# A change to a kernel

A Trainium2 kernel in raw Bass. Each change is traced through the code before it is run; then its result is given, and at the end why.

## The inputs

From the reference program:

~~~python
D_MODEL = 1024
BATCH = 1
SEQ = 512
DEPTH = 2
CHUNK = 64
HEAD_DIM = 64
GROUP_WIDTH = D_MODEL // 4
N_HEADS = GROUP_WIDTH // HEAD_DIM
ROPE_THETA = 10000.0
NEG_INF = -1e30
A_PREV_CHUNKS = 8
REL_CLIP = 128
MLA_NOPE_DIM = HEAD_DIM
MLA_ROPE_DIM = HEAD_DIM // 2
MLA_V_DIM = HEAD_DIM
MLA_Q_RANK = 192
MLA_KV_RANK = 128
Q_BLOCK = 128
SWA_WINDOW = 128
SWA_PREV_CHUNKS = SWA_WINDOW // CHUNK
SWA_KV_HEADS = 2
MEM_LEN = 256
MEM_HEADS = 4
SPLIT_WIDTHS = (
    GROUP_WIDTH, GROUP_WIDTH, GROUP_WIDTH, GROUP_WIDTH,
    MLA_Q_RANK, MLA_KV_RANK, MLA_ROPE_DIM, GROUP_WIDTH,
    GROUP_WIDTH, SWA_KV_HEADS * HEAD_DIM, SWA_KV_HEADS * HEAD_DIM, GROUP_WIDTH,
    GROUP_WIDTH, GROUP_WIDTH,
)
PROJ_WIDTH = sum(SPLIT_WIDTHS)
MIX_WIDTH = D_MODEL
FOURIER_WIDTH = MIX_WIDTH // 2
N_HEADS_2 = (MIX_WIDTH - FOURIER_WIDTH) // HEAD_DIM
N_KV_HEADS = 2
KV_GROUP = N_HEADS_2 // N_KV_HEADS
WINDOW = 128
BLOCK = 128
D_FF = 2816
CONV_WIDTH = 3
EPS = 1e-6
def setup_inputs(seed=0):
    out = dict(first_inputs(seed))
    for name, value in second_inputs(seed + 1).items():
        if name != "x":
            out[name + "_2"] = value
    return out
def setup_inputs(seed=0):
    import zlib
    import numpy as np
    out = dict(_drawn_inputs(seed))
    spreads = {}
    factors = {'rel_bias': 5.623,
     'mla_q_norm': 8.0,
     'w_uq': 2.736,
     'mla_kv_norm': 8.0,
     'swa_sinks': 8.0,
     'norm1_2': 3.302,
     'b_fourier_2': 3.193,
     'q_norm_2': 7.105,
     'k_norm_2': 7.786,
     'sink_2': 8.0,
     'g_fourier_out_2': 6.106,
     'g_attn_out_2': 5.27,
     'norm2_2': 5.481,
     'conv_b_2': 5.363}
    for name, (base, spread) in spreads.items():
        noise = np.random.default_rng([zlib.crc32(name.encode()), seed]).standard_normal(out[name].shape)
        drawn = base * np.exp(spread * noise) if base else spread * noise
        out[name] = __import__('jax').numpy.asarray(drawn.astype(out[name].dtype))
    for name, factor in factors.items():
        out[name] = (out[name] * factor).astype(out[name].dtype)
    return out
~~~

## The kernel

This version passes the check below. Parts that the changes do not touch are left out, as marked.

~~~python
from contextlib import ExitStack
import numpy as np
import concourse.bass as bass
from concourse import mybir
ALU = mybir.AluOpType
ACT = mybir.ActivationFunctionType
AX = mybir.AxisListType
F32 = mybir.dt.float32
F32R = mybir.dt.float32r
I32 = mybir.dt.int32
P = 128
DEPTH = 2
TOK = 512
DM = 1024
KD = DM // P
TT = TOK // P
HD = 64
MEM = 256
FT = 22
HALVES = ((0, 12), (12, 10))
# ... lines 21 to 26 stand in the diff
NEG = -1e30
RING = 4
# ... lines 29 to 35 stand in the diff
    return 2 * k if l == 0 and k < 2 else l * B1_CHUNKS + 2 + k
def b2_chunk(l, k):
# ... lines 38 to 51 stand in the diff
                segs.append((c, early, UP_WIDTH, "up", l * FT, True, PIECES))
            segs.append((c + early, nf - early, UP_WIDTH, "up", l * FT + f0 + early, True, 1))
            segs.append((c + nf, KD, nf * P, f"down{n}", l * KD, True, 1))
# ... lines 55 to 58 left out
AHEAD = 12
CHUNK_CQ, CHUNK_CV, CHUNK_U, CHUNK_CG, CHUNK_BG = 8, 9, 10, 11, 12
# ... lines 61 to 73 stand in the diff
        units += [[], [], [], [("w", l, t)]]
    units += [[("lat_ms", l)]] + [[], [], [], [("w", l, "cq0")]]
    units += [[("lat_q", l), ("lat_kv", l)], [("rot", l, "ck"), ("rot", l, "kr")]] + [[], [], [], [("w", l, "cq1")]]
# ... lines 77 to 87 left out
def ring_plan():
    plan, uses, at = {}, [0] * 8, [0]
    def take(*names, banks=range(RING)):
        for name in names:
            b = banks[at[0] % len(banks)]
            plan[name] = (len(plan), b, uses[b])
            uses[b] += 1
            at[0] += 1
# ... lines 96 to 144 left out
    cols, at = {}, 0
    def add(name, n):
        nonlocal at
        cols[name] = (at, n)
# ... lines 149 to 179 left out
def build(nc, dram, out):
# ... lines 181 to 183 left out
    with ctx:
        base = -(-nc.sbuf_base // 64) * 64
        at = [base]
        def place(name, shape, dt, offset=None):
            size = int(np.prod(shape[1:])) * 4
            where = at[0] if offset is None else offset
            if offset is None:
                at[0] += -(-size // 32) * 32
            return nc.alloc_sbuf_tensor_at(name, shape, dt, offset=where)
        w_hi = place("w_hi", [P, 2, SLOT], F32R)
        w_stage = place("w_stage", [P, 2, SLOT], F32)
        w_lo = place("w_lo", [P, 2, SLOT], F32R)
# ... lines 196 to 199 left out
        probs = place("probs", [P, 3, TOK], F32)
# ... lines 201 to 222 left out
        rtok = place("rtok", [P, 8], F32)
        one_row = place("one_row", [P, 2], F32)
        union = at[0]
        km = place("km", [P, 2, MEM], F32, union)
        vm = place("vm", [P, 2, MEM], F32, union + 2048)
        o1 = [union + 4096]
        def place1(name, shape, dt=F32):
            t = place(name, shape, dt, o1[0])
            o1[0] += int(np.prod(shape[1:])) * 4
            return t
# ... lines 233 to 241 left out
        lat_h = place("lat_h", [P, 3, TOK], F32R, union + 4096)
        lat_l = place("lat_l", [P, 3, TOK], F32R, union + 4096 + 3 * TOK * 4)
        o1[0] = union
# ... lines 245 to 264 stand in the diff
        banks = [ctx.enter_context(nc.psum_tensor(f"ring{i}", [P, 512], F32)) for i in range(RING)]
        s_bank = [ctx.enter_context(nc.psum_tensor(f"scores{i}", [P, 512], F32)) for i in range(2)]
        o_bank = [ctx.enter_context(nc.psum_tensor(f"outs{i}", [P, 512], F32)) for i in range(2)]
        banks += s_bank + o_bank
        sems = {}
        def S(name):
            if name not in sems:
                sems[name] = ctx.enter_context(nc.semaphore(name))
            return sems[name]
        class Chain:
            def __init__(self, eng, name):
                self.eng, self.sem, self.n, self.i, self.per = eng, S(name), 0, None, 0
            def step(self, ins):
                self.n += 1
                ins.then_inc(self.sem, 1)
                self.eng.wait_ge(self.sem, self.n if self.i is None else self.i * self.per + self.n)
# ... lines 281 to 286 left out
        def bank(name):
            return banks[ring[name][1]]
        def wait_full(eng, name, i=None, per=0):
            v = ring[name][0] + 1
            eng.wait_ge(S("ring_full"), v if i is None else i * per + v)
        def freed(name):
            return S(f"ring_freed{ring[name][1]}")
        def wait_taken(eng, name, i=None, per=0):
            v = ring[name][2] + 1
            eng.wait_ge(freed(name), v if i is None else i * per + v)
# ... lines 297 to 300 left out
        def q_of(it):
            b, t, lo = it["branch"], it["pair"], 64 * it["par"]
            cols = slice(it["qt"] * P, it["qt"] * P + P)
# ... lines 304 to 306 left out
        def k_of(it, l):
            b, t, lo, cols = it["branch"], it["pair"], 64 * it["par"], slice(it["k0"] * P, (it["k0"] + it["nb"]) * P)
# ... lines 309 to 342 left out
        def _(sp):
# ... lines 344 to 361 left out
        def _(pool):
            pool.wait_ge(S("one_row_set"), 1)
            def split(slot, chunk, row, use, width, kind, reuse, by_act, pieces):
                if not by_act:
                    pool.wait_ge(S(f"w_landed{slot}"), use(0) * 16 + 16)
                    if reuse:
                        pool.wait_ge(S("w_used"), chunk(-1))
                    for n in range(pieces):
                        cols = slice(n * width // pieces, (n + 1) * width // pieces)
                        ins = nc.gpsimd.tensor_tensor(w_hi[:, slot, cols], w_stage[:, slot, cols],
                                                      one_row[:, 0:1].to_broadcast([P, width // pieces]), ALU.mult)
# ... lines 373 to 384 stand in the diff
        def _(pe):
            used = [False]
            def begin_chunk(c):
                pe.wait_ge(S("w_split"), c + 1)
                used[0] = not isinstance(c, int) or c >= 1
            def mm(o, lhs, rhs, start, stop, last=False):
                ins = nc.tensor.matmul(o, lhs, rhs, start=start, stop=stop, skip_group_check=True)
                if last:
                    ins.then_inc(S("ring_full"), 1)
                elif used[0]:
                    ins.then_inc(S("w_used"), 1)
                    used[0] = False
                return ins
            def r3(o, lh, ll, rh, rl, start, stop, last=False):
                mm(o, ll, rh, start, False)
                mm(o, lh, rl, False, False)
                mm(o, lh, rh, False, stop, last)
            def acquire(name, i=None, per=0):
                v = ring[name][2]
                if v > 0:
                    pe.wait_ge(freed(name), v if i is None else i * per + v)
                return bank(name)
# ... lines 407 to 585 left out
            def u_tile(l, c, t, ch, halves=False):
                o = acquire(("u", l, t, ch))
                for k in range(KD):
                    if halves and k == KD // 2:
                        yield
                    r3(o[:, 0:256], xh[:, k, t * P:t * P + P], xl[:, k, t * P:t * P + P],
# ... lines 592 to 639 stand in the diff
                if t == 0:
                    begin_chunk(c)
# ... lines 642 to 651 left out
            for l in range(DEPTH):
# ... lines 653 to 661 left out
                c0 = b1_chunk(l, 2) - 2
                with pe.Fori(0, AHEAD // 4 - 1) as i:
                    for s in range(2, 4):
                        begin_chunk(i * 2 + (c0 + s))
                        for t in range(2):
                            proj(("w", l, W_IN_TILES[2 * s + t]), (c0 + s) % 2, t, i, 1)
                pe.wait_ge(S("const_loaded"), 16 * 7)
# ... lines 669 to 675 stand in the diff
                        for t in range(2):
                            o = acquire(("wout", l, 2 * s + t), i, 1)
                            for n, k in enumerate(OUT_ORDER):
# ... lines 679 to 696 left out
            for l in range(DEPTH):
                c0 = b2_chunk(l, 0)
# ... lines 699 to 714 left out
                for j in range(TT):
                    ins = nc.tensor.transpose(o[:, j * P:j * P + P], tmp[:, 3, j * P:j * P + P], ident[:, :])
# ... lines 717 to 719 left out
                for t in range(5):
                    x = head_sq(t)
                    for j in range(TT):
                        ins = nc.tensor.matmul(o[:, 8 * t + 2 * j:8 * t + 2 * j + 2], x[:, j * P:j * P + P], head_ones[:, :],
# ... lines 724 to 735 left out
                pe.wait_ge(S("head_inv"), l + 1)
                o = acquire(("k_bc", l))
                for j in range(TT):
                    for h in range(2):
                        ins = nc.tensor.matmul(o[h * HD:h * HD + HD, j * P:j * P + P], head_inv[:, 4, j, h:h + 1].to_broadcast([P, HD]),
                                               ident[:, :], start=True, stop=True, skip_group_check=True)
                ins.then_inc(S("ring_full"), 1)
                attention(PAIRS[DEPTH + l], l, 2, fourier(l, c0))
                mean(("mix_ms", l), 0, y_squares[0:1], after("y_sum", 3 * l + 2), last=False)
                mean(("mix_ms", l), 4, ya_squares[0:1], after("ya_sum", 3 * l + 2), first=False)
# ... lines 746 to 752 stand in the diff
                        for t in range(2):
                            name = ("wo", l, 2 * s + t)
                            o = acquire(name, i, 1)
                            for k in range(KD):
                                if s + t == 0:
                                    pe.wait_ge(S("mix_split"), KD * (DEPTH + l) + k + 1)
                                r3(o[:, :], wtile(w_hi, (c + s) % 2, k, t), wtile(w_lo, (c + s) % 2, k, t), mix_h[:, k, :], mix_l[:, k, :],
                                   k == 0, k == KD - 1, k == KD - 1)
                c = c0 + 13
                for h, (f0, nf) in enumerate(HALVES):
                    first = 0
                    if h == 0:
                        first = 2
                        begin_chunk(c)
# ... lines 767 to 794 left out
        def _(act):
# ... lines 796 to 798 left out
                act.dma_start(dst, src).then_inc(S(name), 16)
            for k in range(0, KD, 2):
# ... lines 801 to 813 stand in the diff
                act.wait_ge(S(f"x_loaded{k // 2}"), 16)
                A(xh[:, k, :], xt[:, k, :], ACT.Copy).then_inc(S("x_hi"), 1)
                if k == 1:
                    act.wait_ge(S("w_landed0"), 16)
                    A(w_hi[:, 0, 0:HALF_SLOT], w_stage[:, 0, 0:HALF_SLOT], ACT.Copy).then_inc(S("first_hi"), 1)
                if k == 3:
                    A(w_hi[:, 0, HALF_SLOT:SLOT], w_stage[:, 0, HALF_SLOT:SLOT], ACT.Copy).then_inc(S("w_hi_done"), 1)
            round_chunk(1)
            def split_memory(l):
                act.wait_ge(S("mem_loaded"), 16 * (l + 1))
                for k in range(KD):
                    A(mem_h[:, k, :], mem_f[:, k, :], ACT.Copy).then_inc(S("mem_hi"), 1)
            split_memory(0)
            def take_memory(l, half, t):
                name = (("mk", "mv")[half], l, t)
                wait_full(act, name)
                A((km, vm)[half][:, t, :], bank(name)[:, 0:MEM], ACT.Copy).then_inc(freed(name), 1)
# ... lines 831 to 835 left out
            def attention(pairs, l, block, take_sums, after_out, between):
                N = len(pairs)
                for t in range(N + 4):
# ... lines 839 to 841 left out
                    if t < N:
                        for it in pairs[t]:
# ... lines 844 to 847 left out
                            A(probs[:, n % 3, 0:w], s_bank[it["par"]][:, 0:w], ACT.Exp, bias=per_row(neg_max, it),
                              scale=1.0 if it["branch"] == "M" else -1.0, accum_out=per_row(row_sum, it)).then_inc(S("exp_done"), 1)
# ... lines 850 to 867 left out
            for l in range(DEPTH):
# ... lines 869 to 1017 left out
                else:
                    for k in range(KD):
                        A(g[:, k, :], xt[:, k, :], ACT.Square).then_inc(S("norm_sq"), 1)
            for l in range(DEPTH):
                def norm_std(name, n=4, scale=1.0):
                    wait_full(act, name)
                    A(stat[:, 0:n], bank(name)[:, 0:n], ACT.Sqrt, bias=V("eps6"), scale=scale).then_inc(freed(name), 1)
                norm_std(("ms", 2 * l))
                for t in range(5):
                    name = ("q", l, t) if t < 4 else ("k", l)
                    wait_full(act, name)
                    A(head_sq(t), bank(name)[:, :], ACT.Square).then_inc(S("head_sq"), 1)
                    if t in (1, 3):
                        round_chunk(b2_chunk(l, 2 + t // 2))
                name = ("tv2", l)
                wait_full(act, name)
                A(v2[:, :, :], bank(name)[:, :].rearrange("p (j c) -> p j c", j=TT), ACT.Copy).then_inc(freed(name), 1)
# ... lines 1035 to 1084 stand in the diff
                    A(ya_squares[k], g[:, 4 + k, :], ACT.Square).then_inc(S("ya_sq"), 1)
                def take_sums(it):
                    evac(("bc", it["o"]), g[:, 4 + it["tile"], :])
                attention(PAIRS[DEPTH + l], l, 2, take_sums, square_pair, fourier())
                norm_std(("mix_ms", l), 8, 2.0)
# ... lines 1090 to 1096 stand in the diff
                    A(xh[:, k, :], xt[:, k, :], ACT.Copy, scale=V((gain, gl), k)).then_inc(S("x_hi"), 1)
# ... lines 1098 to 1112 stand in the diff
                            f = FT * l + f0 + first + s
                            taps = i * 2 + (f0 + first + s)
                            for v, kind in enumerate(("gate", "val")):
                                act.wait_ge(S("normed"), i * 4 + (2 * f + v + 1))
                                A(g[:, 4 * s + 2 + v, :], bank((kind, l, f0 + first + s))[:, :], ACT.Identity, bias=convw[:, l, taps, 4 * v + 3:4 * v + 4],
                                  scale=convw[:, l, taps, 4 * v + 1:4 * v + 2]).then_inc(S("tap_done"), 1)
# ... lines 1119 to 1123 left out
                            A(act_h[:, i * 2 + (first + s), :], o_bank[s][:, :], ACT.Copy).then_inc(S("act_hi"), 1)
# ... lines 1125 to 1153 left out
        def _(dve):
# ... lines 1155 to 1412 left out
            for l in range(DEPTH):
# ... lines 1414 to 1420 left out
                def sum_squares(name, squares, k):
                    dve.wait_ge(S(f"{name}_sq"), 4 * l + k + 1)
                    if k >= 2:
                        dve.wait_ge(S(f"{name}_sum"), 3 * l + k - 1)
                    v.tensor_tensor(squares[0], squares[0], squares[k], ALU.add).then_inc(S(f"{name}_sum"), 1)
# ... lines 1426 to 1442 left out
                v.tensor_tensor(tmp[:, 3, :], bank(name)[:, :], tmp[:, 0, :], ALU.mult).then_inc(freed(name), 1)
# ... lines 1444 to 1447 left out
                v.tensor_tensor(head_inv[:, :, :, :], bank(name)[:, 0:40].rearrange("p (t j h) -> p t j h", t=5, j=TT), inv2,
                                ALU.mult).then_inc(freed(name), 1)
                wait_taken(dve, name)
                dve.sem_inc(S("head_ms"), 1)
                for t in range(5):
# ... lines 1453 to 1457 left out
                    if t == 2:
                        dve.wait_ge(S("head_std"), l + 1)
                        step(v.reciprocal(head_inv[:, :, :, :], head_inv[:, :, :, :]))
                        v.tensor_scalar(head_inv[:, 0:4, :, :], head_inv[:, 0:4, :, :], -1.0, None, ALU.mult).then_inc(S("head_inv"), 1)
                dve.wait_ge(S("rope2_done"), 5 * l + 5)
# ... lines 1463 to 1515 stand in the diff
                        wait_taken(dve, ("bc", it["o"]))
                        dve.wait_ge(S("pv_done"), it["n"] + 1)
                        v.tensor_tensor(g[:, 4 + k, :], o_bank[it["o"] % 2][:, :], g[:, 4 + k, :], ALU.mult).then_inc(S("out_taken"), 1)
# ... lines 1519 to 1522 left out
                v.reciprocal(rtok[:, :], stat[:, :]).then_inc(S("mix_inv"), 1)
# ... lines 1524 to 1528 left out
                dve.sem_inc(freed(("yf_bc", l)), 1)
                dve.sem_inc(freed(("ya_bc", l)), 1)
                mix_lo(KD - 2)
                mix_lo(KD - 1)
                def add_residual(name, k):
                    wait_full(dve, name)
                    v.tensor_tensor(xt[:, k, :], xt[:, k, :], bank(name)[:, :], ALU.add).then_inc(freed(name), 1)
# ... lines 1536 to 1584 left out
def tiles_of(w):
    return np.ascontiguousarray(w.reshape(w.shape[0] // P, P, w.shape[1]).transpose(1, 0, 2))
def padded(a):
    a = a.reshape(P, -1)
    return np.concatenate([a, np.zeros((P, SLOT - a.shape[1]), np.float32)], 1)
def head_cols(heads, first=0):
    return np.concatenate([np.arange(first + h * HD, first + h * HD + HD) for h in heads])
def layouts(i):
# ... lines 1593 to 1595 left out
    mixed = []
    mem_kv = lambda l, half: padded(tiles_of(x["w_mem_kv"][l][:, half * 256:half * 256 + 256]))
    c_order = [0, 2, 1, 3]
    for l in range(DEPTH):
        w = x["w_in"][l]
        cols = {}
        for name, first in (("aq", 0), ("ak", 256), ("av", 512), ("ag", 768), ("bg", 1376), ("mq", 2400), ("mg", 2656)):
            for t in range(2):
                cols[f"{name}{t}"] = w[:, first + t * P:first + t * P + P]
        for name, first in (("cq", 1632), ("cg", 2144)):
# ... lines 1606 to 1623 left out
        rows = np.concatenate([np.arange(512), head_cols(c_order, 512), np.arange(768, 1024)])
# ... lines 1625 to 1627 left out
    w_order = [0, 4, 1, 5, 2, 6, 3, 7]
    s = np.arange(TOK)
# ... lines 1630 to 1636 stand in the diff
        for k in range(2):
# ... lines 1638 to 1646 stand in the diff
    f["mixed"] = np.stack(mixed)
    up = x["w_up_2"].reshape(DEPTH, KD, P, 2, FT, P)
# ... lines 1649 to 1678 left out
    cols, n = vector_columns()
# ... lines 1680 to 1695 left out
        put(("bf", l), by_tile(x["b_fourier_2"][l]))
# ... lines 1697 to 1717 left out
~~~

## The check

Each version is built for the chip and then run in the instruction-level simulator with its race detector on. The run must end, and the outputs must be finite and agree with the reference within bounds. A version can fail by a data race, a semaphore race, a deadlock, NaN or inf, wrong values, a read of memory that it has not written, or a refusal by the build. The simulator fills memory that was never written with NaN and refuses most reads of bytes that still belong to an earlier tile. The race detector takes semaphore waits and drains, with what follows from them, as order. Queue order serves between TensorE's matmuls and transposes, except in the row-tile case below; on another engine it does not order a compute instruction's write after an earlier compute instruction's read, whatever the distance. It also counts as data races, when nothing orders them, two engines on one PSUM bank and 32-partition quadrant, reads included; two matmuls from different row tiles of one tiling mode into one bank and quadrant; and two Pool instructions in which different Q7 cores both read or both write the same 16 partitions, the cores being counted from each operand's start partition. A wait on an engine's compute instruction covers its earlier compute instructions. Most reads of SBUF or PSUM bytes last written under another tensor's name are refused, padding included.

## Change 1, to the kernel above

~~~diff
--- before.py
+++ after.py
@@ -21,6 +21,9 @@
 BIAS_ROW = 640
 SEQF = 258
 SLOT = 2 * 2 * 516
+FOLDED = 256
+SIN_COLS, EDGE_ROW = 2 * SEQF, 2 * SEQF + 2 * FOLDED
+FOLD_COLS = 2 * TOK
 UP_WIDTH = 2 * KD * P
 HALF_SLOT = KD * P
 ALPHA = (2.0 * DEPTH) ** 0.25
@@ -29,7 +32,7 @@
 PIECES = 8
 SCALE_B = float((HD + HD // 2) ** -0.5)
 B1_CHUNKS = 19
-B2_FIRST, B2_CHUNKS = DEPTH * B1_CHUNKS, 13 + 12 + 8 + 10 + 8
+B2_FIRST, B2_CHUNKS = DEPTH * B1_CHUNKS, 12 + 12 + 8 + 10 + 8
 def mem_chunk(l, half):
     return 2 * half + 1 if l == 0 else l * B1_CHUNKS + half
 def b1_chunk(l, k):
@@ -38,14 +41,17 @@
     return B2_FIRST + l * B2_CHUNKS + k
 def segments():
     marks = [(0, True, 1), (b1_chunk(0, AHEAD // 2), True, PIECES), (b1_chunk(1, 0), True, 1),
-             (b1_chunk(1, AHEAD // 2), True, PIECES), (b2_chunk(0, 0), False, PIECES), (b2_chunk(0, 2), True, PIECES), (b2_chunk(0, 13), None, 0)]
+             (b1_chunk(1, AHEAD // 2), True, PIECES), (b2_chunk(0, 0), False, PIECES), (b2_chunk(0, 2), True, PIECES),
+             (b2_chunk(0, 7), "fold", PIECES), (b2_chunk(0, 8), True, PIECES), (b2_chunk(0, 12), None, 0)]
     segs = [(c, end - c, SLOT, "mixed", c, by_act, pieces) for (c, by_act, pieces), (end, _, _) in zip(marks, marks[1:])]
     for l in range(DEPTH):
         if l:
-            row = b2_chunk(0, 13) + 13 * (l - 1)
+            row = b2_chunk(0, 12) + 12 * (l - 1)
             segs.append((b2_chunk(l, 0), 2, SLOT, "mixed", row, True, 1))
-            segs.append((b2_chunk(l, 2), 11, SLOT, "mixed", row + 2, True, PIECES))
-        c = b2_chunk(l, 13)
+            segs.append((b2_chunk(l, 2), 5, SLOT, "mixed", row + 2, True, PIECES))
+            segs.append((b2_chunk(l, 7), 1, SLOT, "mixed", row + 7, "fold", PIECES))
+            segs.append((b2_chunk(l, 8), 4, SLOT, "mixed", row + 8, True, PIECES))
+        c = b2_chunk(l, 12)
         for n, (f0, nf) in enumerate(HALVES):
             early = 2 if n == 0 else 0
             if early:
@@ -61,13 +67,13 @@
 OUT_ORDER = [0, 1, 6, 7, 4, 5, 2, 3]
 def fourier_units(l):
     units = []
-    for c in range(2):
-        for t in range(TT):
-            if (c, t) >= (0, 2):
-                units += [[], [("u", l, t, c)]] if c == 0 else [[("u", l, t, c)]]
-    units += [[("A", l, f, c)] for f in range(4) for c in range(2)]
-    units += [[("Pj", l, j)] for j in range(4)] + [[("Qj", l, j)] for j in range(4)]
-    return units + [[], []] + [[("y", l, o)] for o in range(4)]
+    for n in range(2, 2 * TT):
+        units += [[], [("u", l, n % TT, n // TT)]]
+    units += [[], [("A", l, 1, 0)]] + [[("A", l, cs, i)] for cs, i in ((0, 0), (1, 1), (0, 1))]
+    units += [[("pq", l, n)] for n in range(5)]
+    for o in range(4):
+        units += [[("yP", l, o)], [("yQ", l, o)]]
+    return units
 def b1_units(l):
     units = []
     for t in ("bkv", "bq0", "bq1", "ck"):
@@ -245,20 +251,21 @@
         mix_h = place("mix_h", [P, KD, TOK], F32R, union)
         mix_l = place("mix_l", [P, KD, TOK], F32R, union + 16384)
         u_h, u_l = place1("u_h", [P, TT, TOK], F32R), place1("u_l", [P, TT, TOK], F32R)
-        a_h, a_l = place1("a_h", [P, 4, 2 * SEQF], F32R), place1("a_l", [P, 4, 2 * SEQF], F32R)
-        f_h = place("f_h", [P, 4, TOK], F32R, union)
-        f_l = place("f_l", [P, 4, TOK], F32R, union + 4 * TOK * 4)
+        a_h, a_l = place1("a_h", [P, 4, SEQF], F32R), place1("a_l", [P, 4, SEQF], F32R)
+        pq_h = place("pq_h", [P, 5, SEQF], F32R, union)
+        pq_l = place("pq_l", [P, 5, SEQF], F32R, union + 5 * SEQF * 4 + 24)
+        y_sq = place("y_sq", [P, 4, TOK], F32, union + 4 * TT * TOK * 2)
         act_h = place("act_h", [P, 12, TOK], F32R, union)
         act_l = place("act_l", [P, 12, TOK], F32R, union + 12 * TOK * 4)
         q2, k2, v2 = place1("q2", [P, 4, TOK]), place1("k2", [P, TOK]), place1("v2", [P, TT, P])
-        pj = place1("pj", [P, 4, SEQF])
-        sq = place1("sq", [P, 2, TOK])
+        eo = place1("eo", [P, 2, 3, P])
+        w_fold = place1("w_fold", [P, 2 * FOLD_COLS])
+        yp = place1("yp", [P, 2, SEQF])
         head_inv = place("head_inv", [P, 5, TT, 2], F32, o1[0])
-        pj_sq = place("pj_sq", [P, 2, TOK], F32, o1[0] - (4 * SEQF + 2 * TOK) * 4)
-        y_squares = [sq[:, 0, :], sq[:, 1, :], pj_sq[:, 0, :], pj_sq[:, 1, :]]
+        y_squares = [y_sq[:, k, :] for k in range(4)]
         ya_squares = [tmp[:, 1, :], tmp[:, 2, :], tmp[:, 3, :], probs[:, 0, :]]
         def head_sq(t):
-            return (probs[:, 0, :], probs[:, 1, :], probs[:, 2, :], sq[:, 0, :], sq[:, 1, :])[t]
+            return (probs[:, 0, :], probs[:, 1, :], probs[:, 2, :], w_fold[:, 0:TOK], w_fold[:, TOK:2 * TOK])[t]
         def V(name, k=0, n=1, rows=slice(0, P)):
             c0 = vec_cols[name][0] + k
             return vec[rows, c0:c0 + n]
@@ -373,12 +380,23 @@
                     ins.then_inc(S("w_hi_done"), 1)
                 if not reuse and slot == 0:
                     return
+                source = w_stage[:, slot, :]
+                if by_act == "fold":
+                    source, width = w_fold, 2 * FOLD_COLS
+                    pool.wait_ge(S(f"w_landed{slot}"), use(0) * 16 + 16)
+                    for n in range(pieces):
+                        first = n % (pieces // 2) * 2 * FOLD_COLS // pieces
+                        cols = slice(first, first + 2 * FOLD_COLS // pieces)
+                        mirrored = slice(FOLD_COLS + first, FOLD_COLS + first + 2 * FOLD_COLS // pieces)
+                        ins = nc.gpsimd.tensor_tensor(w_fold[:, mirrored if 2 * n >= pieces else cols], w_stage[:, slot, cols],
+                                                      w_stage[:, slot, mirrored], ALU.subtract if 2 * n >= pieces else ALU.add)
+                    ins.then_inc(S("w_folded"), 1)
                 pool.wait_ge(S("w_hi_done"), chunk(1))
                 if not reuse:
                     pool.wait_ge(S("w_split"), 1)
                 for n in range(pieces):
                     cols = slice(n * width // pieces, (n + 1) * width // pieces)
-                    ins = nc.gpsimd.tensor_tensor(w_lo[:, slot, cols], w_stage[:, slot, cols], w_hi[:, slot, cols].bitcast(F32), ALU.subtract)
+                    ins = nc.gpsimd.tensor_tensor(w_lo[:, slot, cols], source[:, cols], w_hi[:, slot, cols].bitcast(F32), ALU.subtract)
                 ins.then_inc(S("w_split"), 1)
             stream_loop(pool, split)
         @block.tensor
@@ -592,48 +610,69 @@
                        w_hi[:, c % 2, k * 256:k * 256 + 256], w_lo[:, c % 2, k * 256:k * 256 + 256],
                        k == 0, k == KD - 1, k == KD - 1)
             def fourier(l, c0):
-                for ch in range(2):
-                    if ch == 1:
+                for n in range(2, 2 * TT):
+                    if n == TT:
                         begin_chunk(c0 + 4)
-                    for t in range(TT):
-                        if (ch, t) >= (0, 2):
-                            yield from u_tile(l, c0 + 3 + ch, t, ch, halves=ch == 0)
-                            yield
+                    yield from u_tile(l, c0 + 3 + n // TT, n % TT, n // TT, halves=True)
+                    yield
                 c = c0 + 5
                 begin_chunk(c)
+                def table(arr, t, cs):
+                    return arr[:, c % 2, t * 2 * SEQF + cs * SEQF:t * 2 * SEQF + cs * SEQF + SEQF]
+                def sequence_transform(cs, i, last=True):
+                    pe.wait_ge(S("u_split"), 2 * TT * l + TT * (i + 1))
+                    o = acquire(("A", l, cs, i))
+                    f = slice(FOLDED * cs + i * P, FOLDED * cs + i * P + P)
+                    for t in range(TT):
+                        r3(o[:, 0:SEQF], u_h[:, t, f], u_l[:, t, f], table(w_hi, t, cs), table(w_lo, t, cs),
+                           t == 0, t == TT - 1, last and t == TT - 1)
+                    return o
+                o = sequence_transform(1, 0, last=False)
+                yield
+                f = slice(FOLDED, FOLDED + 1)
                 for t in range(TT):
-                    wait_taken(pe, ("u", l, t, 1))
-                for f in range(4):
-                    for cs in range(2):
-                        o = acquire(("A", l, f, cs))
-                        for t in range(TT):
-                            w = slice(t * 2 * SEQF + cs * SEQF, t * 2 * SEQF + cs * SEQF + SEQF)
-                            r3(o[:, 0:SEQF], u_h[:, t, f * P:f * P + P], u_l[:, t, f * P:f * P + P], w_hi[:, c % 2, w], w_lo[:, c % 2, w],
-                               t == 0, t == TT - 1, t == TT - 1)
-                        yield
-                for f in (2, 3):
-                    for cs in range(2):
-                        wait_taken(pe, ("A", l, f, cs))
-                for cs in range(2):
-                    c = c0 + 6 + cs
-                    begin_chunk(c)
-                    for j in range(4):
-                        o = acquire((("Pj", "Qj")[cs], l, j))
-                        for f in range(4):
-                            w = slice(f * TOK + j * P, f * TOK + j * P + P)
-                            r3(o[:, 0:SEQF], w_hi[:, c % 2, w], w_lo[:, c % 2, w], a_h[:, f, cs * SEQF:cs * SEQF + SEQF],
-                               a_l[:, f, cs * SEQF:cs * SEQF + SEQF], f == 0, f == 3, f == 3)
-                        yield
+                    r3(o[0:1, 0:SEQF], u_h[:, t, f], u_l[:, t, f], table(w_hi, t, 0), table(w_lo, t, 0), t == 0, t == TT - 1, t == TT - 1)
                 yield
-                yield
-                c = c0 + 8
+                for cs, i in ((0, 0), (1, 1), (0, 1)):
+                    sequence_transform(cs, i)
+                    yield
+                c = c0 + 6
                 begin_chunk(c)
-                pe.wait_ge(S("f_split"), 4 * (l + 1))
+                for i in range(2):
+                    wait_taken(pe, ("A", l, 1, i))
+                for i in range(2):
+                    o = acquire(("pq", l, i))
+                    for k in range(2):
+                        w = slice(SIN_COLS + k * FOLDED + i * P, SIN_COLS + k * FOLDED + i * P + P)
+                        r3(o[:, 0:SEQF], w_hi[:, c % 2, w], w_lo[:, c % 2, w], a_h[:, 2 + k, :], a_l[:, 2 + k, :], k == 0, k == 1, k == 1)
+                    yield
+                for i in range(2):
+                    wait_taken(pe, ("A", l, 0, i))
+                for i in range(3):
+                    m = P if i < 2 else 1
+                    o = acquire(("pq", l, 2 + i))
+                    for k in range(2):
+                        w = slice(k * SEQF + i * P, k * SEQF + i * P + m)
+                        r3(o[0:m, 0:SEQF], w_hi[:, c % 2, w], w_lo[:, c % 2, w], a_h[:, k, :], a_l[:, k, :], k == 0, False)
+                    w = slice(EDGE_ROW + i * P, EDGE_ROW + i * P + m)
+                    r3(o[0:m, 0:SEQF], w_hi[0:1, c % 2, w], w_lo[0:1, c % 2, w], a_h[0:1, 2, :], a_l[0:1, 2, :], False, True, True)
+                    yield
+                c = c0 + 7
+                begin_chunk(c)
+                for n in range(5):
+                    wait_taken(pe, ("pq", l, n))
                 for ot in range(4):
-                    o = acquire(("y", l, ot))
-                    for j in range(4):
-                        w = slice(j * TOK + ot * P, j * TOK + ot * P + P)
-                        r3(o[:, :], w_hi[:, c % 2, w], w_lo[:, c % 2, w], f_h[:, j, :], f_l[:, j, :], j == 0, j == 3, j == 3)
+                    o = acquire(("yP", l, ot))
+                    for k in range(2):
+                        w = slice(k * TOK + ot * P, k * TOK + ot * P + P)
+                        r3(o[:, 0:SEQF], w_hi[:, c % 2, w], w_lo[:, c % 2, w], pq_h[:, 2 + k, :], pq_l[:, 2 + k, :], k == 0, False)
+                    w = slice(FOLD_COLS + ot * P, FOLD_COLS + ot * P + P)
+                    r3(o[:, 0:SEQF], w_hi[0:1, c % 2, w], w_lo[0:1, c % 2, w], pq_h[0:1, 4, :], pq_l[0:1, 4, :], False, True, True)
+                    yield
+                    o = acquire(("yQ", l, ot))
+                    for k in range(2):
+                        w = slice(FOLD_COLS + k * TOK + ot * P, FOLD_COLS + k * TOK + ot * P + P)
+                        r3(o[:, 0:SEQF], w_hi[:, c % 2, w], w_lo[:, c % 2, w], pq_h[:, k, :], pq_l[:, k, :], k == 0, k == 1, k == 1)
                     yield
             def memory(l, half, t):
                 c = mem_chunk(l, half)
@@ -669,7 +708,7 @@
                 for t in range(2):
                     transpose_all(("tv", l, f"av{t}"), ("w", l, f"av{t}"), qb[:, t, :])
                 attention(PAIRS[l], l, 1, later_projections(l, c0))
-                c = c0 + 13
+                c = c0 + 12
                 with pe.Fori(0, 2) as i:
                     for s in range(2):
                         begin_chunk(i * 2 + (c + s))
@@ -746,7 +785,7 @@
                 pe.wait_ge(S("mix_inv"), l + 1)
                 spread(("yf_bc", l), rtok, 0)
                 spread(("ya_bc", l), rtok, 4)
-                c = c0 + 9
+                c = c0 + 8
                 with pe.Fori(0, 2) as i:
                     for s in range(2):
                         begin_chunk(i * 2 + (c + s))
@@ -801,13 +840,17 @@
                 load(xt[:, k:k + 2, :], dram["x"][:, k:k + 2, :], f"x_loaded{k // 2}")
             def load_bias(l):
                 load(bias_r[:, :, :], bass.AP(dram["relb"].tensor, l * 4 * BIAS_ROW + 1, [[1, P], [BIAS_ROW, 4], [1, TOK]]), "bias_loaded")
-            def round_chunk(c, width=SLOT, half=None):
+            def round_chunk(c, width=SLOT, half=None, folded=None):
                 first, last = (0, width) if half is None else (half * width // 2, (half + 1) * width // 2)
+                source = w_stage[:, c % 2, :] if folded is None else w_fold
                 if half != 1:
-                    act.wait_ge(S(f"w_landed{c % 2}"), c // 2 * 16 + 16)
+                    if folded is None:
+                        act.wait_ge(S(f"w_landed{c % 2}"), c // 2 * 16 + 16)
+                    else:
+                        act.wait_ge(S("w_folded"), folded + 1)
                     if c >= 2:
                         act.wait_ge(S("w_used"), c - 1)
-                ins = A(w_hi[:, c % 2, first:last], w_stage[:, c % 2, first:last], ACT.Copy)
+                ins = A(w_hi[:, c % 2, first:last], source[:, first:last], ACT.Copy)
                 if half != 0:
                     ins.then_inc(S("w_hi_done"), 1)
             for k in range(KD):
@@ -1035,50 +1078,61 @@
                 act.wait_ge(S("head_ms"), l + 1)
                 chain.step(A(head_inv[:, 0:4, :, :], head_inv[:, 0:4, :, :], ACT.Sqrt, bias=V("eps6x64"), scale=64.0))
                 A(head_inv[:, 4, :, :], head_inv[:, 4, :, :], ACT.Sqrt, bias=V("eps6")).then_inc(S("head_std"), 1)
-                def u_hi(t, ch):
-                    name = ("u", l, t, ch)
+                def u_side(n):
+                    name = ("u", l, n % TT, n // TT)
                     wait_full(act, name)
-                    A(u_h[:, t, ch * 256:ch * 256 + 256], bank(name)[:, 0:256], ACT.Copy, scale=rtok[:, t:t + 1]).then_inc(S("u_hi"), 1)
-                for t in range(2):
-                    u_hi(t, 0)
+                    A(eo[:, n % 2, 0, :], bank(name)[:, P:2 * P], ACT.Copy, scale=rtok[:, n % TT:n % TT + 1]).then_inc(S("u_side"), 1)
+                def parts(tile, n):
+                    return tile[:, n % TT, :].rearrange("p (s c) -> p s c", s=2)[:, :, n // TT * P:n // TT * P + P]
+                def u_hi(n):
+                    wait_taken(act, ("u", l, n % TT, n // TT))
+                    A(parts(u_h, n), eo[:, n % 2, 1:3, :], ACT.Copy).then_inc(S("u_hi"), 1)
+                for n in range(2):
+                    u_side(n)
                 round_chunk(b2_chunk(l, 4))
                 def fourier():
-                    for ch in range(2):
-                        for t in range(TT):
-                            if (ch, t) >= (0, 2):
-                                if ch == 0:
-                                    yield
-                                u_hi(t, ch)
-                                if t == 3:
-                                    round_chunk(b2_chunk(l, 5 + ch))
-                                yield
-                    for f in range(4):
-                        for cs in range(2):
-                            name = ("A", l, f, cs)
-                            wait_full(act, name)
-                            A(a_h[:, f, cs * SEQF:cs * SEQF + SEQF], bank(name)[:, 0:SEQF], ACT.Copy).then_inc(S("a_hi"), 1)
-                            yield
-                    round_chunk(b2_chunk(l, 7))
-                    for j in range(4):
-                        name = ("Pj", l, j)
+                    for n in range(2, 2 * TT):
+                        if n == 2:
+                            u_hi(0)
+                        if n in (4, 5):
+                            round_chunk(b2_chunk(l, 5), half=n - 4)
+                        yield
+                        u_hi(n - 1)
+                        u_side(n)
+                        if n == 2 * TT - 1:
+                            u_hi(n)
+                        yield
+                    round_chunk(b2_chunk(l, 6))
+                    yield
+                    for cs, i in ((1, 0), (0, 0), (1, 1), (0, 1)):
+                        name = ("A", l, cs, i)
                         wait_full(act, name)
-                        A(pj[:, j, :], bank(name)[:, 0:SEQF], ACT.Copy).then_inc(freed(name), 1)
-                        yield
-                    round_chunk(b2_chunk(l, 8))
-                    for j in range(4):
-                        act.wait_ge(S("f_ready"), 4 * l + j + 1)
-                        A(f_h[:, j, :], sq[:, j % 2, :], ACT.Copy).then_inc(S("f_hi"), 1)
-                        yield
-                    round_chunk(b2_chunk(l, 9))
-                    yield
-                    yield
+                        A(a_h[:, 2 * cs + i, :], bank(name)[:, 0:SEQF], ACT.Copy).then_inc(S("a_hi"), 1)
+                        yield
+                    for n in range(5):
+                        name, rows = ("pq", l, n), slice(0, P if n < 4 else 1)
+                        wait_full(act, name)
+                        A(pq_h[rows, n, :], bank(name)[rows, 0:SEQF], ACT.Copy).then_inc(S("pq_hi"), 1)
+                        if n < 2:
+                            round_chunk(b2_chunk(l, 7), 2 * FOLD_COLS, half=n, folded=l)
+                        yield
+                    def square(ot):
+                        wait_taken(act, ("yQ", l, ot))
+                        A(y_squares[ot], g[:, ot, :], ACT.Square).then_inc(S("y_sq"), 1)
                     for ot in range(4):
-                        name = ("y", l, ot)
+                        name = ("yP", l, ot)
                         wait_full(act, name)
-                        A(g[:, ot, :], bank(name)[:, :], ACT.Identity, bias=V(("bf", l), ot)).then_inc(freed(name), 1)
-                        wait_taken(act, name)
-                        A(y_squares[ot], g[:, ot, :], ACT.Square).then_inc(S("y_sq"), 1)
-                        yield
+                        A(yp[:, ot % 2, :], bank(name)[:, 0:SEQF], ACT.Identity, bias=V(("bf", l), ot)).then_inc(freed(name), 1)
+                        if ot == 0:
+                            round_chunk(b2_chunk(l, 8), half=0)
+                        yield
+                        if ot == 0:
+                            round_chunk(b2_chunk(l, 8), half=1)
+                        else:
+                            square(ot - 1)
+                        yield
+                    square(3)
+                    yield
                 def square_pair(it):
                     k = it["tile"]
                     act.wait_ge(S("out_taken"), it["o"] + 1)
@@ -1090,7 +1144,7 @@
                 for k in range(KD):
                     act.wait_ge(S("mix_normed"), KD * l + k + 1)
                     A(mix_h[:, k, :], g[:, k, :], ACT.Copy).then_inc(S("mix_hi"), 1)
-                round_chunk(b2_chunk(l, 10))
+                round_chunk(b2_chunk(l, 9))
                 def prepare_norm(names, gain, gl, k):
                     wait_taken(act, names(k))
                     A(g[:, k, :], xt[:, k, :], ACT.Square).then_inc(S("norm_sq"), 1)
@@ -1098,15 +1152,15 @@
                 for k in range(KD):
                     prepare_norm(lambda k: ("wo", l, k), "g2", l, k)
                     if k in (1, 3, 5):
-                        round_chunk(b2_chunk(l, 11 + k // 2), SLOT if k < 5 else UP_WIDTH)
+                        round_chunk(b2_chunk(l, 10 + k // 2), SLOT if k < 5 else UP_WIDTH)
+                round_chunk(b2_chunk(l, 13), UP_WIDTH)
+                norm_std(("ms", 2 * l + 1))
                 round_chunk(b2_chunk(l, 14), UP_WIDTH)
-                norm_std(("ms", 2 * l + 1))
-                round_chunk(b2_chunk(l, 15), UP_WIDTH)
                 def round_weights(i, c, width):
                     act.wait_ge(S(f"w_landed{c % 2}"), i * 16 + (c // 2 * 16 + 16))
                     act.wait_ge(S("w_used"), i * 2 + (c - 1))
                     A(w_hi[:, c % 2, 0:width], w_stage[:, c % 2, 0:width], ACT.Copy).then_inc(S("w_hi_done"), 1)
-                c0 = b2_chunk(l, 13)
+                c0 = b2_chunk(l, 12)
                 for h, (f0, nf) in enumerate(HALVES):
                     def glu(i, first, width):
                         for s in range(2):
@@ -1463,53 +1517,56 @@
                 name = ("k_bc", l)
                 wait_full(dve, name)
                 v.tensor_tensor(k2[:, :], k2[:, :], bank(name)[:, :], ALU.mult).then_inc(freed(name), 1)
-                def u_lo(t, ch):
-                    name = ("u", l, t, ch)
-                    cols = slice(ch * 256, ch * 256 + 256)
-                    dve.wait_ge(S("u_hi"), 8 * l + 4 * ch + t + 1)
-                    v.scalar_tensor_tensor(out=u_l[:, t, cols], in0=bank(name)[:, 0:256], scalar=rtok[:, t:t + 1],
-                                           in1=u_h[:, t, cols].bitcast(F32), op0=ALU.mult, op1=ALU.subtract).then_inc(freed(name), 1)
-                for t in range(2):
-                    u_lo(t, 0)
+                def u_fold(n):
+                    name, t = ("u", l, n % TT, n // TT), n % TT
+                    dve.wait_ge(S("u_side"), 2 * TT * l + n + 1)
+                    for part, op in ((1, ALU.add), (2, ALU.subtract)):
+                        ins = v.scalar_tensor_tensor(out=eo[:, n % 2, part, :], in0=bank(name)[:, 0:P], scalar=rtok[:, t:t + 1],
+                                                     in1=eo[:, n % 2, 0, :], op0=ALU.mult, op1=op)
+                    ins.then_inc(freed(name), 1)
+                def parts(tile, n):
+                    return tile[:, n % TT, :].rearrange("p (s c) -> p s c", s=2)[:, :, n // TT * P:n // TT * P + P]
+                def u_lo(n):
+                    dve.wait_ge(S("u_hi"), 2 * TT * l + n + 1)
+                    v.tensor_tensor(parts(u_l, n), eo[:, n % 2, 1:3, :], parts(u_h, n).bitcast(F32), ALU.subtract).then_inc(S("u_split"), 1)
+                for n in range(2):
+                    u_fold(n)
                 def fourier():
-                    for ch in range(2):
-                        for t in range(TT):
-                            if (ch, t) >= (0, 2):
-                                if ch == 0:
-                                    yield
-                                u_lo(t, ch)
-                                yield
-                    for f in range(4):
-                        for cs in range(2):
-                            name = ("A", l, f, cs)
-                            cols = slice(cs * SEQF, cs * SEQF + SEQF)
-                            dve.wait_ge(S("a_hi"), 8 * l + 2 * f + cs + 1)
-                            v.tensor_tensor(a_l[:, f, cols], bank(name)[:, 0:SEQF], a_h[:, f, cols].bitcast(F32), ALU.subtract).then_inc(freed(name), 1)
-                            yield
-                    for j in range(4):
-                        yield
-                    for j in range(4):
-                        name = ("Qj", l, j)
-                        wait_taken(dve, ("Pj", l, j))
+                    for n in range(2, 2 * TT):
+                        if n == 2:
+                            u_lo(0)
+                        yield
+                        u_lo(n - 1)
+                        dve.wait_ge(S("u_split"), 2 * TT * l + n - 1)
+                        u_fold(n)
+                        if n == 2 * TT - 1:
+                            u_lo(n)
+                        yield
+                    yield
+                    for k, (cs, i) in enumerate(((1, 0), (0, 0), (1, 1), (0, 1))):
+                        name = ("A", l, cs, i)
+                        dve.wait_ge(S("a_hi"), 4 * l + k + 1)
+                        v.tensor_tensor(a_l[:, 2 * cs + i, :], bank(name)[:, 0:SEQF], a_h[:, 2 * cs + i, :].bitcast(F32),
+                                        ALU.subtract).then_inc(freed(name), 1)
+                        yield
+                    for n in range(5):
+                        name, rows = ("pq", l, n), slice(0, P if n < 4 else 1)
+                        dve.wait_ge(S("pq_hi"), 5 * l + n + 1)
+                        v.tensor_tensor(pq_l[rows, n, :], bank(name)[rows, 0:SEQF], pq_h[rows, n, :].bitcast(F32),
+                                        ALU.subtract).then_inc(freed(name), 1)
+                        yield
+                    for ot in range(4):
+                        yield
+                        name = ("yQ", l, ot)
+                        wait_taken(dve, ("yP", l, ot))
                         wait_full(dve, name)
-                        ft = sq[:, j % 2, :]
-                        v.tensor_tensor(ft[:, 0:257], pj[:, j, 0:257], bank(name)[:, 0:257], ALU.subtract)
-                        v.tensor_tensor(ft[:, 257:512], pj[:, j, 255:0:-1], bank(name)[:, 255:0:-1], ALU.add).then_inc(freed(name), 1)
-                        wait_taken(dve, name)
-                        dve.sem_inc(S("f_ready"), 1)
-                        if j >= 1:
-                            f_lo(j - 1)
-                        yield
-                    f_lo(3)
-                    for _ in range(4):
-                        yield
-                    for k in range(1, 4):
-                        sum_squares("y", y_squares, k)
-                        yield
-                def f_lo(j):
-                    dve.wait_ge(S("f_hi"), 4 * l + j + 1)
-                    v.tensor_tensor(f_l[:, j, :], sq[:, j % 2, :], f_h[:, j, :].bitcast(F32), ALU.subtract).then_inc(S("f_split"), 1)
-                    dve.wait_ge(S("f_split"), 4 * l + j + 1)
+                        v.tensor_tensor(g[:, ot, 0:257], yp[:, ot % 2, 0:257], bank(name)[:, 0:257], ALU.subtract)
+                        v.tensor_tensor(g[:, ot, 257:512], yp[:, ot % 2, 255:0:-1], bank(name)[:, 255:0:-1], ALU.add).then_inc(freed(name), 1)
+                        if ot >= 2:
+                            sum_squares("y", y_squares, ot - 1)
+                        yield
+                    sum_squares("y", y_squares, 3)
+                    yield
                 def take_pair(it, part):
                     k = it["tile"]
                     if part == 0:
@@ -1630,7 +1687,17 @@
     th = 2 * np.pi * ((s[:, None] * s[None, :]) % TOK) / TOK
     cosm, sinm = np.cos(th), np.sin(th)
     seq = np.concatenate([cosm[:, :SEQF], sinm[:, :SEQF]], 1).astype(np.float32)
-    cd, sd = (cosm / TOK).astype(np.float32), (sinm / TOK).astype(np.float32)
+    mirror = (TOK - np.arange(FOLDED)) % TOK
+    mirror[0] = FOLDED
+    def halved(t, axis):
+        a, b = np.take(t, [0], axis), np.take(t, [FOLDED], axis)
+        middle = np.take(t, np.arange(1, FOLDED), axis)
+        return np.concatenate([(a + b) / 2, middle, (a - b) / 2], axis)
+    cos_t = halved(halved(cosm[:FOLDED + 1, :FOLDED + 1] / TOK, 0), 1)
+    by_rows = lambda t: tiles_of(np.pad(t, ((0, 0), (0, t.shape[1] % 2)))).reshape(P, -1)
+    edge = np.zeros((P, SEQF))
+    edge[0, :FOLDED + 1] = cos_t[FOLDED]
+    channel = np.concatenate([by_rows(cos_t[:FOLDED]), by_rows(sinm[:FOLDED, :FOLDED] / TOK), edge], 1).astype(np.float32)
     for l in range(DEPTH):
         w = x["w_in_2"][l]
         q = w[:, head_cols(w_order, 512)]
@@ -1638,9 +1705,10 @@
             mixed.append(padded(tiles_of(q[:, k * 256:k * 256 + 256])))
         mixed.append(padded(tiles_of(w[:, 1024:1280])))
         for k in range(2):
-            mixed.append(padded(tiles_of(w[:, k * 256:k * 256 + 256])))
-        for m in (seq, cd, sd, x["w_fourier_2"][l]):
-            mixed.append(padded(tiles_of(m)))
+            mixed.append(padded(tiles_of(w[:, np.concatenate([np.arange(k * P, k * P + P), mirror[k * P:k * P + P]])])))
+        wf = x["w_fourier_2"][l]
+        for m in (tiles_of(seq), channel, tiles_of(np.concatenate([wf[:FOLDED], wf[mirror]], 0))):
+            mixed.append(padded(m))
         wo = x["w_o_2"][l][np.concatenate([np.arange(512), head_cols(w_order, 512)])]
         for k in range(4):
             mixed.append(padded(tiles_of(wo[:, k * 256:k * 256 + 256])))
~~~

### Trace

1. Hunks in order.
- Constants: FOLDED=256, SIN_COLS=516, EDGE_ROW=1028, FOLD_COLS=1024.
- B2_CHUNKS 51 to 50; `segments()` moves the block 2 up-projections from chunk 13 to 12 and marks chunk 7 "fold".
- `fourier_units`: new names A(cs,i), pq, yP, yQ on the ring.
- SBUF: a_h/a_l halved; pq_h, pq_l, y_sq, eo, w_fold, yp added; f_h, pj, sq removed; head_sq moved.
- Pool: fold into w_fold, semaphore w_folded, `source` for w_lo.
- PE `fourier` rewritten.
- PE: a `c = c0 + 13` becomes `c0 + 12`, before the "wout" loop.
- PE: `c = c0 + 9` becomes `c0 + 8`, before the "wo" loop.
- ACT: `round_chunk(folded=)`, new fourier, later rounds shifted down by one.
- DVE: u_fold, u_lo, new fourier. Host: tables, mirrored columns and rows.

2. Layout. u_h and u_l take union+0..16384; a_h 16384..20512; a_l to 24640; q2 to 32832; k2 to 34880; v2 to 36928; eo to 40000; w_fold to 48192; yp to 50256. pq_h is 0..5160 and pq_l 5184..10344. Does pq overwrite u early? ACT writes pq_h after `wait_full` of pq 0, behind every A matmul. y_sq (16384..24576) lies over a_h and a_l, and is written after a yQ bank is taken, past the pq matmuls. q2 now lies under mix_l, which is written only after mix_inv, past attention. No overlap found in time.

3. Fold on Pool. n=0: `first`=0, columns 0..255 plus 1024..1279, ADD. n=4: `first`=0 again, SUBTRACT into 1024..1279. n=7: 768..1023 into 1792..2047. Operands are SBUF fp32 from partition 0. w_lo reads w_fold only after `w_hi_done`, whose ACT copy waited `w_folded`. The GPSIMD page of the Trainium skill says consecutive Pool instructions are no barrier between cores; that semaphore chain supplies the order. Earlier users of w_fold, head_sq(3) and (4), were read by PE before chunk 4 began, and chunk 7 lands only after chunk 5's slot is free.

4. eo rotation. DVE u_fold(2) writes eo slot 0, which u_lo(0) and u_hi(0) read. DVE waited u_hi for u_lo(0), then `S("u_split"), 2 * TT * l + n - 1` = 1, which is u_lo(0) complete. ACT u_side(2) follows u_hi(0), which waited u(0) taken. At n=7 the wait is 6, covering u_lo(5), the last user of slot 1. Ordered.

5. Mathematics. Row 0 of A(1,0) is replaced by the cosine transform of u0-u256. The sine table's row 0 is zero, so the replacement is harmless there, and `a_h[0:1, 2, :]` with EDGE_ROW supplies the (a-b)/2 term. The start on `o[0:1]` clears bits only; the PSUM page says data stays, and the other rows of that quadrant are complete. P and Q recombine through yp as before, with the bias added once.

6. yP/yQ. yp slot 0 at ot=2: ACT already ran square(0), which waited yQ 0 taken. y_sq counts 1..4 fit sum_squares(1..3). Closed by `wait_taken(act, ("yQ", l, ot))`.

7. The chunk bases. Which block does `c = c0 + 12` belong to? Its neighbours are `attention(PAIRS[l], l, 1, later_projections(l, c0))` and `acquire(("wout", l, 2 * s + t), i, 1)`: block 1. There `c0 = b1_chunk(l, 2) - 2`, so for l=0 c0 = 2. B1_CHUNKS stays 19, so layer 0 owns chunks 0..18, and the four "wout" chunks of the passing code are 15..18. `CHUNK_BG` = 12 names c0+12 = 14 as the bg projection. Nothing in block 1's loading or host layout moved.

8. By hand, l=0. `used[0]` becomes True at every `begin_chunk` with c>=1, so the first matmul after it raises w_used by one. Through chunk 14 in the later projections w_used is 14. Now the "wout" loop, i=0, s=0, begins chunk 14 again: `w_split >= 15` already holds. PE presumably takes slot (14)%2 = 0, as the "wo" loop's `(c + s) % 2` does, and its first matmul raises w_used to 15. PE still has the rest of output tiles 0 and 1 to read from slot 0.

9. What does 15 release? ACT rounds chunk 16 into slot 0 with `act.wait_ge(S("w_used"), c - 1)`, that is 15. In the passing code 15 meant that chunk 15 had begun in slot 1 and slot 0 was finished. Now it is met by the first matmul reading slot 0. ACT's write to `w_hi[:, 0, ...]` therefore has no edge after PE's remaining reads of it. Next, i=0, s=1 begins chunk 15 and raises 16, which releases the rounding of chunk 17 into slot 1 while slot 1 is read. The pattern repeats for 18. Pool's w_lo follows ACT's w_hi_done, so w_lo has the same hole.

10. Could another wait close it? ACT's block 1 rounding lines are left out. In block 2 the same stage rounds the second chunk ahead of the output projection (`round_chunk(b2_chunk(l, 9))` before prepare_norm), and the next only after two tiles are taken. If block 1 is laid out alike, chunk 16 is rounded before any "wout" bank is taken. If it stood later, the race could be absent, but the weights would still be bg's for the first pair of tiles.

11. Block 2's own base. The line before `for h, (f0, nf) in enumerate(HALVES):` remains `c = c0 + 13`, while segments and ACT now put the first up chunk at 12. After "wo" (chunks 8..11) w_used stands at chunk 11's count. ACT's `round_chunk(b2_chunk(l, 13), UP_WIDTH)` needs chunk 12 begun. PE skips 12 and waits for w_split of 13, which needs that rounding. Neither moves: a hang in block 2, layer 0, certain by the printed lines.

12. Does the block 1 slip itself hang? Chunk 14 counts twice and 18 not at all, so w_used is again in step at chunk 19. Block 1 runs on, with wrong weights.

13. Remaining places: chunks 8 to 14 on ACT shift consistently. ACT's fourier generator now has 31 yields against 30 units; how it is drained is left out.

14. Weighing. The base edit landed on block 1's loop, and block 2's was left. Met first is the unordered overwrite of w_hi under PE's "wout" reads in block 1, layer 0; a detector that goes by order should flag it whatever the timing. The hang in block 2 would come much later, and wrong values only at the end. Forecast: a data race, with the hang as the alternative if unseen waits order block 1.

Verdict before the run: it fails with a data race (chance of passing: 2 in 100).

### Result

The version was refused by the build.

~~~text
AssertionError: SBUF tensor head_inv_116 offset=224304 not aligned to 32
  line 1782, in kernel: build(nc, dram, out)
  line 264, in build: head_inv = place("head_inv", [P, 5, TT, 2], F32, o1[0])
  line 198, in place: return nc.alloc_sbuf_tensor_at(name, shape, dt, offset=where)
~~~

## Trying a fix

The message refuses `head_inv` because its offset 224304 is not a multiple of 32. `place` rounds up only without an explicit offset, and `place1` advances `o1[0]` by exact bytes. The change puts `yp` last: 2 * 258 * 4 = 2064 bytes, 16 more than 64 * 32, so `o1[0]` goes from union + 48192 to union + 50256, off by 16. The new `yp` line set this off; the other sizes are multiples of 32. A repair must round the start of `head_inv` up, which moves no other tensor. Steps 7 and 11 found a second slip: block 1's output base must stay `c0 + 13`, since `B1_CHUNKS` is still 19, and block 2's up base must be `c0 + 12`. Both are mended.

~~~diff
--- before.py
+++ after.py
@@ -262,5 +262,5 @@
         w_fold = place1("w_fold", [P, 2 * FOLD_COLS])
         yp = place1("yp", [P, 2, SEQF])
-        head_inv = place("head_inv", [P, 5, TT, 2], F32, o1[0])
+        head_inv = place("head_inv", [P, 5, TT, 2], F32, -(-o1[0] // 32) * 32)
         y_squares = [y_sq[:, k, :] for k in range(4)]
         ya_squares = [tmp[:, 1, :], tmp[:, 2, :], tmp[:, 3, :], probs[:, 0, :]]
@@ -709,5 +709,5 @@
                     transpose_all(("tv", l, f"av{t}"), ("w", l, f"av{t}"), qb[:, t, :])
                 attention(PAIRS[l], l, 1, later_projections(l, c0))
-                c = c0 + 12
+                c = c0 + 13
                 with pe.Fori(0, 2) as i:
                     for s in range(2):
@@ -798,5 +798,5 @@
                                 r3(o[:, :], wtile(w_hi, (c + s) % 2, k, t), wtile(w_lo, (c + s) % 2, k, t), mix_h[:, k, :], mix_l[:, k, :],
                                    k == 0, k == KD - 1, k == KD - 1)
-                c = c0 + 13
+                c = c0 + 12
                 for h, (f0, nf) in enumerate(HALVES):
                     first = 0
~~~

`head_inv` starts at 224320 and its 160 bytes end at 224480, below the old `head_inv`'s end at union + 53568. Block 1 again uses chunks 15 to 18 and block 2's up-projections begin at 12, as `segments()` and ACT do. The unit counts of the Fourier generators agree at 30, with one trailing step as DVE had before. Remaining risks are the one-chunk "fold" segment in the left-out stream loop and the one-row, one-column matmuls. A pass is more likely than not. Chance of passing: 71 in 100.

The patched version passed the check.

The run confirms that the patched version builds and passes the check; it was not run on a chip. The patch cures the refusal by giving `head_inv` an aligned address, and gives up 16 bytes. The rounding is not the only possible repair, as "must" suggests: 16 bytes of padding after `yp` would give the same start. No part of the change is undone except the wrong base in block 1. `place1` still does not round, so a tensor added after `yp` would start misaligned.

## Why change 1 failed

As `place` calls it here, the allocator takes an SBUF tensor only at a multiple of 32, and an explicit offset reaches it as written.

The `head_inv` line also stands in the kernel before the change. There `pj` (4128 bytes) and `sq` (4096) came last, so the running end fell at union + 53408 = 1669 × 32. Those sizes, and no rounding, protected it.

On a chip. The build refuses this version, so no program exists and nothing reaches a chip.

The trace in hindsight. Step 2 went wrong. It ran the sizes to "yp to 50256" and stopped before `head_inv`, which takes exactly that address. It asked only whether tensors overlap, and so treated any byte offset as acceptable. The printed code hints at the rule twice: the rounding to 32 in `place`, and the added `+ 24` in `union + 5 * SEQF * 4 + 24`, which lifts 5160 to 5184.

Step 14 calls the race "met first", but a refusal by the build precedes any run. The swapped bases of steps 7 to 11 are a real slip in the printed code. The race of step 9 and the hang of step 11 were never run, since the patched version corrects both bases together with the offset.

To carry over. When a change adds, removes, resizes or reorders tensors placed at hand-computed SBUF offsets, divide every resulting start by the allocator's 32 bytes, including unchanged tensors placed at the running end, as well as checking for overlap.
